# A change to a kernel

A Trainium2 kernel in raw Bass. Each change is traced through the code before it is run; then its result is given, and at the end why.

## The inputs

From the reference program:

~~~python
D_MODEL = 2048
BATCH = 1
SEQ = 256
DEPTH = 2
CHUNK = 64
RMS_EPS = 1e-6
A_HEAD_DIM = 64
A_HEADS = (D_MODEL // 2) // A_HEAD_DIM
A_KV_HEADS = A_HEADS // 4
A_Q_PER_KV = A_HEADS // A_KV_HEADS
A_WIDTH = A_HEADS * A_HEAD_DIM
A_KV_WIDTH = A_KV_HEADS * A_HEAD_DIM
WINDOW = 128
WIN_CHUNKS = WINDOW // CHUNK
BAND = WIN_CHUNKS * CHUNK
GMLP_BLOCK = 128
B_GROUP_DIM = 128
B_GROUPS = (D_MODEL // 2) // B_GROUP_DIM
B_WIDTH = B_GROUPS * B_GROUP_DIM
HYB_IN_WIDTH = A_WIDTH + 2 * A_KV_WIDTH + 2 * B_WIDTH
HYB_MIX_WIDTH = A_WIDTH + B_WIDTH
C_HEAD_DIM = 128
C_HEADS = D_MODEL // C_HEAD_DIM
C_WIDTH = C_HEADS * C_HEAD_DIM
SB_QBLOCK = 128
FFN_HIDDEN = ((8 * D_MODEL // 3 + 255) // 256) * 256
N_EVEN = (DEPTH + 1) // 2
N_ODD = DEPTH // 2
kernel_name = "hybrid_swa_gmlp_stickbreaking_encoder"
_drawn_inputs = setup_inputs
def setup_inputs(seed: int = 0) -> dict:
    key = jax.random.key(seed)
    ks = jax.random.split(key, 20)
    nrm = lambda k, shape, scale: jax.random.normal(k, shape, jnp.float32) * scale
    return {
        "x": nrm(ks[0], (BATCH, SEQ, D_MODEL), 1.0),
        "mixer_norm_w": 1.0 + nrm(ks[1], (DEPTH, D_MODEL), 0.02),
        "ffn_norm_w": 1.0 + nrm(ks[2], (DEPTH, D_MODEL), 0.02),
        "w_ffn_gate": nrm(ks[3], (DEPTH, D_MODEL, FFN_HIDDEN), D_MODEL ** -0.5),
        "w_ffn_up": nrm(ks[4], (DEPTH, D_MODEL, FFN_HIDDEN), D_MODEL ** -0.5),
        "w_ffn_down": nrm(ks[5], (DEPTH, FFN_HIDDEN, D_MODEL), FFN_HIDDEN ** -0.5),
        "hyb_w_in": nrm(ks[6], (N_EVEN, D_MODEL, HYB_IN_WIDTH), D_MODEL ** -0.5),
        "hyb_q_norm_w": 1.0 + nrm(ks[7], (N_EVEN, A_HEAD_DIM), 0.02),
        "hyb_k_norm_w": 1.0 + nrm(ks[8], (N_EVEN, A_HEAD_DIM), 0.02),
        "hyb_sinks": nrm(ks[9], (N_EVEN, A_HEADS), 0.5),
        "hyb_gate_norm_w": 1.0 + nrm(ks[10], (N_EVEN, B_GROUPS, B_GROUP_DIM), 0.02),
        "hyb_w_spatial": nrm(ks[11], (N_EVEN, B_GROUPS, GMLP_BLOCK, GMLP_BLOCK), GMLP_BLOCK ** -0.5),
        "hyb_b_spatial": 1.0 + nrm(ks[12], (N_EVEN, B_GROUPS, GMLP_BLOCK), 0.02),
        "hyb_w_out": nrm(ks[13], (N_EVEN, HYB_MIX_WIDTH, D_MODEL), HYB_MIX_WIDTH ** -0.5),
        "sb_w_qkv": nrm(ks[14], (N_ODD, D_MODEL, 3 * C_WIDTH), D_MODEL ** -0.5),
        "sb_w_out": nrm(ks[15], (N_ODD, C_WIDTH, D_MODEL), C_WIDTH ** -0.5),
    }
def setup_inputs(seed=0):
    import zlib
    import numpy as np
    out = dict(_drawn_inputs(seed))
    spreads = {}
    factors = {'mixer_norm_w': 2.754,
     'ffn_norm_w': 3.141,
     'hyb_q_norm_w': 8.0,
     'hyb_k_norm_w': 8.0,
     'hyb_sinks': 7.168,
     'hyb_gate_norm_w': 7.041,
     'hyb_b_spatial': 6.128}
    for name, (base, spread) in spreads.items():
        noise = np.random.default_rng([zlib.crc32(name.encode()), seed]).standard_normal(out[name].shape)
        drawn = base * np.exp(spread * noise) if base else spread * noise
        out[name] = __import__('jax').numpy.asarray(drawn.astype(out[name].dtype))
    for name, factor in factors.items():
        out[name] = (out[name] * factor).astype(out[name].dtype)
    return out
~~~

## The kernel

This version passes the check below. Parts that the changes do not touch are left out, as marked.

~~~python
from contextlib import ExitStack
import numpy as np
import concourse.bass as bass
import concourse.mybir as mybir
from concourse.alu_op_type import AluOpType as ALU
F32 = mybir.dt.float32
F32R = mybir.dt.float32r
ACTF = mybir.ActivationFunctionType
AX = mybir.AxisListType
P = 128
SEQ = 256
D = 2048
TT = SEQ // P
KT = D // P
# ... lines 15 to 18 left out
A_DIM, A_HEADS, A_KV = 64, 16, 4
A_PER = A_HEADS // A_KV
# ... lines 21 to 25 left out
GRP = CH // P
BLK = 32
QUARTERS = P // BLK
# ... lines 29 to 31 left out
PHASES = [
# ... lines 33 to 36 left out
RING = 4
UNIT = 4
XT_PIECES = [0, 2, 4, 6, 8, 12, KT]
PIECE_AT = {0: 0, 1: 1, 2: 2, 3: 3, 4: 4, 6: 5}
WARM_UP = 14
AHEAD = 2
FOLD_LAG = 8
# ... lines 44 to 51 stand in the diff
def seven_steps(a, b, tiles, order):
    A, B = (lambda k: ("plain", a, k)), (lambda k: ("plain", b, k))
    front = [A(4), A(6), ("outer", a, 0), ("P", -1, 0), B(4), ("corner", b, 0), B(6), ("R", -1, 0), A(8), ("Q", -1, 0), ("outer", a, 2), ("W", a, 0)]
    sums = dict(SUM_AT)
    short = [("outer", a, 0), ("P", -1, 0), ("corner", b, 0), ("R", -1, 0), ("outer", a, 2), ("Q", -1, 0), ("W", a, 0)]
    if order == "opening":
        sums = {8: "P", 10: "R", 13: "W"}
        steps = [A(4), A(6), B(4), B(6), A(8), A(10), B(8), B(10)] + short + [A(12), A(14), B(12), B(14)]
        units = [(a, 4), (b, 4), (a, 8), (b, 8), (a, 0), (b, 0), (a, 12), (b, 12)]
    elif order == "together" and tiles == 12:
        sums = {2: "P", 6: "R", 9: "W"}
        steps = front[:8] + [("outer", a, 2), ("Q", -1, 0), ("W", a, 0), A(8), A(10), B(8), B(10)]
        units = [(a, 4), (b, 0), (a, 0), (b, 4), (a, 8), (b, 8)]
# ... lines 65 to 70 stand in the diff
    return steps, units, sums
class Pair:
# ... lines 73 to 82 stand in the diff
        self.index, self.s, self.c, self.k0, self.kind, self.pair = index, s, c, k0, kind, pair
        self.unit, self.part = unit, k0 % UNIT // 2
        self.slot, self.raw_slot = index % RING, unit % RING
class Iteration:
    def __init__(self, ph, i, base, chunk0, unit0, pair0):
        self.ph, self.i, self.base = ph, i, base
        self.units = [(c, k) for c in range(ph.chunks) for k in range(0, ph.tiles, UNIT)]
        self.paired = ph.name in ("out", "down") or ph.name == "qkv" and i == 0
        self.seven = ph.name == "up"
# ... lines 92 to 100 left out
        steps = [("plain", c, k + 2 * q) for c, k in self.units for q in range(2)]
        of = [None] * len(steps)
        if self.seven or ph.adds:
            steps, of, units = [], [], []
            for a in range(0, ph.chunks, 2):
                plain = ph.name == "out" or a and (ph.renews or ph.n == len(PHASES) - 1)
                if plain:
                    mine = [(c, k) for c, k in self.units if c in (a, a + 1)]
                    steps += [("plain", c, k + 2 * q) for c, k in mine for q in range(2)]
                    of += [None] * (2 * len(mine))
# ... lines 111 to 117 stand in the diff
                of += [pair] * len(pair.steps)
# ... lines 119 to 125 stand in the diff
            for h in mine:
                h.opens, h.closes = h is mine[0], h is mine[-1]
        self.slots = len(self.halves)
        self.ends = [max(h.s for h in self.halves if h.c == c) + 1 for c in range(ph.chunks)]
        self.chunk0 = chunk0
    def unit_of(self, c, k):
        return self.unit0 + self.units.index((c, k - k % UNIT))
    def pair_of(self, c):
# ... lines 134 to 144 stand in the diff
    def pair(self, c):
        return (self.chunk0 + c) % 2
    def fold_at(self, c):
        return self.ends[c] + (2 if self.paired and c == 1 and self.ph.name != "up" else 0)
# ... lines 149 to 157 left out
class Phase:
    def __init__(self, n, sums, taken):
        self.n = n
        self.name, self.count, self.chunks, self.tiles, self.part = PHASES[n]
        self.layer = 0 if n < LAYER1 else 1
# ... lines 163 to 165 left out
        self.before, self.rows0, self.up0, self.read0, self.turn0, self.fold0 = sums
# ... lines 167 to 179 left out
    def fold(self, i):
        return self.fold0 + i
def make_phases():
    out, sums, taken = [], [0] * 6, [0, 0, 0, 0]
    for n in range(len(PHASES)):
        ph = Phase(n, tuple(sums), taken)
# ... lines 186 to 191 left out
ITERATIONS = [it for ph in PH for it in ph.iterations]
HALVES = [(it, h) for it in ITERATIONS for h in it.halves]
UNITS = [(it, u) for it in ITERATIONS for u in range(len(it.units))]
PAIRS = [pair for it in ITERATIONS for pair in it.pairs]
# ... lines 196 to 205 left out
FOLD_AT = ([group_start(g) + 6 + AHEAD for g in range(A_KV)]
           + [it.base + it.fold_at(c) + AHEAD for it in ITERATIONS if it.ph.folds and it.ph.n
              for c in ([1] if it.ph.name == "up" else [c for c in range(3) if QKV[it.i][c][0] != "v"] if it.ph.name == "qkv" else range(it.ph.chunks))])
def splits(F):
    return sum(split for split, _ in FOLDS[:F])
# ... lines 211 to 214 left out
        for it in QKV0 for c in range(3) if QKV[it.i][c][0] == "k"]
# ... lines 216 to 242 left out
def build(nc, x, xT, normw, w_gate, w_up, w_down, w_in, qkw, sinks, gnw, ws, bs, w_out0, w_qkv, w_out1,
          ident, dist, tri, strict, out):
    es = ExitStack()
    with es:
        def sem(name):
            return es.enter_context(nc.semaphore(name))
        def sb(name, shape, dt=F32, ctx=None):
            return (ctx or es).enter_context(nc.sbuf_tensor(name, shape, dt))
        xT_hi = sb("xT_hi", [P, KT, SEQ], F32R)
        xT_lo = sb("xT_lo", [P, KT, SEQ], F32R)
        w_hi = sb("w_hi", [P, RING, 2, CH], F32R)
        w_lo = sb("w_lo", [P, RING, 2, CH], F32R)
# ... lines 255 to 262 left out
        raw = sb("raw", [P, RING, 4, CH])
# ... lines 264 to 276 left out
        step = sb("step", [P, 16])
# ... lines 278 to 281 left out
        sums = sb("sums", [P, TT * A_PER])
# ... lines 283 to 296 left out
            us = sb("us", [P, TT, CH], F32, c0)
            p_folded = sb("p_folded", [P, TT, CH], F32, c0)
            p_spread = sb("p_spread", [P, TT, QUARTERS, P], F32, c0)
# ... lines 300 to 306 stand in the diff
            v1_hi, v1_lo = (sb(n, [P, CH], F32R, c3) for n in ("v1_hi", "v1_lo"))
            v1_2 = sb("v1_2", [P, CH], F32, c3)
            qT1_hi, qT1_lo = (sb(n, [P, GRP, P], F32R, c3) for n in ("qT1_hi", "qT1_lo"))
            kT1_hi, kT1_lo = (sb(n, [P, GRP, SEQ], F32R, c3) for n in ("kT1_hi", "kT1_lo"))
# ... lines 311 to 317 left out
        acc = es.enter_context(nc.psum_tensor("acc", [P, 2, TT, CH], F32))
        turn_zb = es.enter_context(nc.psum_tensor("turn_zb", [P, 4 * CH], F32))
        turn, zb, z1 = turn_zb[:, 0:2 * CH], turn_zb[:, 2 * CH:], turn_zb[:, CH:]
        product = {n: turn_zb[:, q * CH:(q + 1) * CH] for q, n in enumerate((1, 5, 6, 7))}
        FORMS = {"P": (5, 0), "Q": (7, 2), "R": (6, 1)}
# ... lines 323 to 331 left out
        raw_landed = [sem(f"raw_landed{q}") for q in range(RING)]
        xt_hi = sem("xt_hi")
        xt_lo = sem("xt_lo")
        hi_ready = sem("hi_ready")
        lo_ready = sem("lo_ready")
        products_done = sem("products_done")
# ... lines 338 to 342 left out
        fold_done, fold_out, fold_landed, fold_hi, fold_lo = (sem(n) for n in ("fold_done", "fold_out", "fold_landed", "fold_hi", "fold_lo"))
# ... lines 344 to 360 left out
        q_added = sem("q_added")
        sum_made, first_taken, corr_made, hid_made = sem("sum_made"), sem("first_taken"), sem("corr_made"), sem("hid_made")
        s_made, s_rounded, s_split = sem("s_made"), sem("s_rounded"), sem("s_split")
        sm_made, sm_rounded, sm_split, x_corrected = sem("sm_made"), sem("sm_rounded"), sem("sm_split"), sem("x_corrected")
        SMALL = [(ident_sb[:], ident), (tri_sb[:], tri), (strict_sb[:], strict), (dist_sb[:, 0, :], dist[:, 0:P]),
                 (dist_sb[0:CHUNK, 1, :], dist[0:CHUNK, P + CHUNK:2 * P + CHUNK]), (dist_sb[CHUNK:P, 1, :], dist[CHUNK:P, 2 * P:3 * P]),
                 (sinks_sb[:], sinks), (bs_sb[:], bs), (qkw_sb[:, 0:2], qkw), (gnw_sb[:], gnw),
                 (wsT[0:CHUNK], ws[0:CHUNK]), (wsT[CHUNK:P, :, CHUNK:P], ws[CHUNK:P, :, CHUNK:P])]
# ... lines 369 to 381 stand in the diff
            return (m_hi, m_lo) if ph.name in ("out", "down") else (xT_hi, xT_lo)
        u_col, g_col = A_W + 2 * A_KVW, A_W + 2 * A_KVW + B_W
# ... lines 384 to 416 left out
        def _(sp):
            def load_x(piece):
                k0, k1 = XT_PIECES[piece:piece + 2]
                sp.dma_start(xT_raw[:, k0:k1, :], xT[:, k0:k1, :]).then_inc(xt_landed[piece], 16)
            def unit(it, n):
                ph, u = it.ph, it.unit0 + n
                c, k0 = it.units[n]
# ... lines 424 to 443 left out
        def _(pool):
# ... lines 445 to 447 left out
            pool.wait_ge(hi_ready, 9)
            for dst, src in SMALL:
                pool.dma_start(dst, src).then_inc(small_landed, 16)
            def bounce(F):
# ... lines 452 to 460 left out
                else:
                    back = spread[:, F % 2, :, :, :]
                    if F >= A_KV + 2:
                        split, g = FOLDS[F - 2]
                        if split:
                            pool.wait_ge(fold_lo, splits(F - 2) + 1)
# ... lines 467 to 471 left out
            def bounce_weights(g):
# ... lines 473 to 477 left out
                if g:
                    pool.wait_ge(turned, QKV0[0].ph.turn(g - 1) + 1)
# ... lines 480 to 503 stand in the diff
                pool.dma_start(out.rearrange("(t p) d -> p t d", p=P)[:, :, c * CH:(c + 1) * CH],
                               x_sb[:, :, c * CH:(c + 1) * CH]).then_inc(stored, 16)
            pool.wait_ge(stored, 16 * (D // CH - 1))
        @block.scalar
        def _(act):
# ... lines 509 to 518 left out
            def half(it, h):
                if h.index in PIECE_AT:
# ... lines 521 to 524 left out
                    for k in range(*XT_PIECES[piece:piece + 2]):
                        ins = nc.scalar.activation(xT_hi[:, k, :], xT_raw[:, k, :], ACTF.Copy, scale=normw_sb[:, 0, k:k + 1])
                    ins.then_inc(xt_hi, 1)
# ... lines 528 to 541 stand in the diff
                    if scale is None:
                        ins = nc.scalar.activation(d, s, ACTF.Copy)
                    else:
                        ins = nc.scalar.activation(d, s, ACTF.Copy, scale=scale[n])
# ... lines 546 to 554 left out
            def take_root(name):
                r, n = ROOT[name], roots_per(name)
                log_and_exp()
                act.wait_ge(root_var, r + 1)
                nc.scalar.activation(log[:, 0:n], var[:, 0:n], ACTF.Ln).then_inc(root_log, 1)
                act.wait_ge(root_log, r + 1)
# ... lines 561 to 568 stand in the diff
                for c in range(it.ph.chunks):
                    if t == it.ends[c]:
                        if it.pairs and c >= it.pairs[0].a:
                            act.wait_ge(corr_made, (it.pair_of(c) or it.pairs[-1]).n + 1)
                        for tt in range(TT):
                            act.wait_ge(x_added, 2 * (before * (D // CH) + c) + tt + 1)
                            nc.scalar.activation(zb[:, tt * CH:(tt + 1) * CH], x_sb[:, tt, c * CH:(c + 1) * CH], ACTF.Square,
                                                 accum_out=squares[:, tt, c:c + 1]).then_inc(squared, 1)
                    if t == it.take_at(c):
                        F = it.ph.fold(c)
# ... lines 579 to 583 left out
            def in_work(t):
                ph = PH[0]
                if 3 <= t <= 6:
                    nc.scalar.activation(xt_squares[t - 3], xT_raw[:, 4 * t - 12:4 * t - 8, :].rearrange("p k t -> p (k t)"),
                                         ACTF.Square).then_inc(xt_squared, 1)
                if t == 9:
                    take_root("x")
                if t == 12:
                    act.wait_ge(acc_read, 2)
                    nc.scalar.activation(sq[:, :, 0:A_KVW], kv[:, :, 0:A_KVW], ACTF.Square).then_inc(a_squared, 1)
                    take_root("k")
                if t == 13:
# ... lines 596 to 598 left out
                    nc.scalar.activation(v2[CHUNK:P, 1, :], kv[0:CHUNK, 1, A_KVW:], ACTF.Copy).then_inc(v_ready, 1)
# ... lines 600 to 611 left out
                for b in range(2):
                    if t == G_AT[b]:
                        act.wait_ge(acc_read, 2 * (3 + 2 * b) + 2)
                        nc.scalar.activation(gs[:, :, :], gs[:, :, :], ACTF.Gelu_apprx_tanh).then_inc(g_gelu, 1)
                        other_table()
                    if t == G_AT[b] + 1:
# ... lines 618 to 620 left out
                        nc.scalar.activation(sq[:, :, :], gs[:, :, :], ACTF.Square).then_inc(a_squared, 1)
                    if t == G_AT[b] + 2:
                        take_root(f"g{b}")
                    if t == U_AT[b]:
                        act.wait_ge(acc_read, 2 * (4 + 2 * b) + 2)
                        nc.scalar.activation(us[:, :, :], us[:, :, :], ACTF.Gelu_apprx_tanh).then_inc(u_gelu, 1)
# ... lines 627 to 637 left out
                for g in range(A_KV):
                    s = group_start(g)
                    if t - s in EXP_AT:
                        log_and_exp()
                        act.wait_ge(top_ready, g + 1)
                        for n in EXP_AT[t - s]:
                            a = att[:, n // A_PER, n % A_PER, :]
                            nc.scalar.activation(a, a, ACTF.Exp, bias=neg_top[:, n:n + 1], accum_out=sums[:, n:n + 1])
                        if n == TT * A_PER - 1:
# ... lines 647 to 666 stand in the diff
                        act.wait_ge(products_done, 2 * (it.base + pair.summed))
                        nc.scalar.activation(corr[:, 0, :], product[1], ACTF.Copy).then_inc(first_taken, 1)
            def up_work(it, t):
                ph, i = it.ph, it.i
                first_product(it, t)
                if t == it.ends[0] + 1:
# ... lines 673 to 677 left out
                    else:
                        nc.scalar.activation(hid[:, :, :], hid[:, :, :], ACTF.Silu).then_inc(silu_done, 1)
                    other_table()
                if t == it.take_at(1):
                    F = ph.fold(i)
# ... lines 683 to 685 left out
            def qkv_chunks(it, t):
                ph = it.ph
                for c, (name, g) in enumerate(QKV[it.i]):
                    if name == "v":
                        if t == it.ends[c]:
                            if g:
                                act.wait_ge(turned, ph.turn(g - 1) + 1)
                            for tt, v in enumerate((v1_hi, v1_2)):
                                act.wait_ge(products_done, 2 * it.last_half(c) + tt + 1)
                                nc.scalar.activation(v[:, :], acc[:, it.pair(c), tt, :], ACTF.Copy, scale=rstd[:, tt:tt + 1]).then_inc(v_rounded, 1)
                    elif t == it.split_at(c):
                        q = name == "q"
                        F = ph.fold(2 * g + (not q))
# ... lines 699 to 742 left out
        def _(dve):
            links = [0]
            def link(ins):
                links[0] += 1
                ins.then_inc(dve_chain, 1)
                dve.wait_ge(dve_chain, links[0])
            def half(it, h):
                if h.index in PIECE_AT:
                    piece = PIECE_AT[h.index]
                    dve.wait_ge(xt_hi, piece + 1)
                    for k in range(*XT_PIECES[piece:piece + 2]):
                        ins = nc.vector.scalar_tensor_tensor(out=xT_lo[:, k, :], in0=xT_raw[:, k, :], scalar=normw_sb[:, 0, k:k + 1],
                                                             in1=f32(xT_hi[:, k, :]), op0=ALU.mult, op1=ALU.subtract)
                    ins.then_inc(xt_lo, 1)
# ... lines 757 to 800 stand in the diff
                link(nc.vector.tensor_tensor(forms[:, 0], a21, a22, ALU.subtract))
                link(nc.vector.tensor_tensor(forms[:, 1], a11, forms[:, 0], ALU.subtract))
# ... lines 803 to 809 stand in the diff
                link(nc.vector.tensor_tensor(corr[:, 2, :], corr[:, 0, :], product[6], ALU.subtract))
                link(nc.vector.tensor_tensor(corr[:, 1, :], product[7], corr[:, 2, :], ALU.add))
                nc.vector.tensor_tensor(corr[:, 2:4, :], product[5].unsqueeze(1).to_broadcast([P, TT, CH]), corr[:, 2:0:-1, :],
                                        ALU.subtract).then_inc(corr_made, 1)
            def residual_ready(ph, c):
                if ph.before == 0:
                    dve.wait_ge(x_landed, 16)
                else:
                    dve.wait_ge(x_added, 2 * ((ph.before - 1) * (D // CH) + c) + 2)
                    dve.wait_ge(squared, 2 * ph.rows0 * (D // CH))
            def corrected(ph, pair, c):
# ... lines 821 to 823 left out
                nc.vector.tensor_tensor(xs, xs, corr[:, 2 * (c % 2):2 * (c % 2) + TT, :], ALU.add).then_inc(x_corrected, TT)
# ... lines 825 to 858 left out
            def fold(F, src):
                dve.wait_ge(fold_out, 16 * F)
                for tt in range(TT):
                    ins = nc.vector.transpose((p_folded if F < A_KV else folded)[:, tt, :].rearrange("p (b k t) -> p b k t", b=QUARTERS, k=GRP),
                                              src[:, tt, :].rearrange("p (k b j) -> p b k j", k=GRP, b=QUARTERS))
                ins.then_inc(fold_done, 1)
# ... lines 865 to 878 left out
            def leave(it, c):
# ... lines 880 to 884 left out
                elif ph.name == "qkv":
# ... lines 886 to 888 left out
                    elif name == "k":
                        dve.wait_ge(fold_done, ph.fold(2 * g) + 1)
                        evacuate(it, c, qk1)
                elif it.seven:
                    dve.wait_ge(corr_made, it.pairs[0].n + 1)
                    if c == 0:
                        dve.wait_ge(products_done, 2 * it.last_half(0) + TT)
                        nc.vector.tensor_tensor(hid[:, :, :], acc[:, it.pair(0), :, :], corr[:, 0:TT, :], ALU.add).then_inc(acc_read, TT)
                        return
                    dve.wait_ge(products_done, 2 * it.last_half(1) + TT)
                    nc.vector.tensor_tensor(corr[:, TT:, :], acc[:, it.pair(1), :, :], corr[:, TT:, :], ALU.add).then_inc(acc_read, TT)
# ... lines 900 to 913 left out
                else:
                    residual_ready(ph, c)
                    for tt in range(TT):
                        if it.pair_of(c):
                            dve.wait_ge(x_corrected, 4 * BACK_PAIRS.index(it.pair_of(c)) + 2 * (c % 2) + tt + 1)
                        dve.wait_ge(products_done, 2 * it.last_half(c) + tt + 1)
                        xs = x_sb[:, tt, c * CH:(c + 1) * CH]
# ... lines 921 to 930 stand in the diff
                    for c in (pair.a, pair.b):
                        if t == pair.summed + (c % 2 if it.ph.tiles == KT else 0):
                            corrected(it.ph, pair, c)
                before, row, name = residual_of(it.ph)
                if row is None:
                    return
                for c in range(it.ph.chunks):
                    if t == it.fold_at(c):
                        dve.wait_ge(x_added, 2 * (before * (D // CH) + c) + 2)
                        fold(it.ph.fold(c), x_sb[:, :, c * CH:(c + 1) * CH])
                    if t == it.take_at(c):
                        F = it.ph.fold(c)
# ... lines 943 to 951 left out
            def in_work(t):
                ph = PH[0]
                if 5 <= t <= 7:
# ... lines 955 to 957 left out
                    nc.vector.tensor_tensor(xt_squares[0], xt_squares[0], xt_squares[t - 4], ALU.add).then_inc(xt_summed, 1)
                if t == 9:
                    dve.wait_ge(xt_ssq, 1)
                    nc.vector.tensor_scalar(var[:, 0:TT], zb[:, :].rearrange("p (b c) -> p b c", b=TT)[:, :, 0], 1.0 / D, EPS,
                                            ALU.mult, ALU.add).then_inc(root_var, 1)
# ... lines 963 to 1074 left out
            def qkv_chunks(it, t):
                ph = it.ph
                for c, (name, g) in enumerate(QKV[it.i]):
# ... lines 1078 to 1084 left out
                    F = ph.fold(2 * g + (not q))
# ... lines 1086 to 1094 left out
            def qkv_groups(ph, t):
                for g, zt in enumerate(Z_AT):
# ... lines 1097 to 1122 left out
                    if t == W_FOLD_AT[g]:
# ... lines 1124 to 1127 left out
                        second = work[:, 0:8 * P].rearrange("p (k o b j) -> p o b k j", k=GRP, o=2, b=QUARTERS)
                        first = work[:, 8 * P:].rearrange("p (k b j) -> p b k j", k=GRP, b=QUARTERS)
# ... lines 1130 to 1163 left out
        def _(pe):
# ... lines 1165 to 1178 left out
            def half(it, h):
# ... lines 1180 to 1183 left out
                if h.index == len(HALVES) - 1:
                    pe.wait_ge(lo_ready, h.index + 1)
                    for tt in range(TT):
                        dst, at = acc[:, it.pair(h.c), tt, :], slice(tt * P, (tt + 1) * P)
# ... lines 1188 to 1197 left out
                pe.wait_ge(hi_ready, h.index + 1)
                for tt in range(TT):
                    if h.opens and it.chunk0 + h.c >= 2:
                        pe.wait_ge(*evacuated(*CHUNKS[it.chunk0 + h.c - 2], tt))
                    dst, at = acc[:, it.pair(h.c), tt, :], slice(tt * P, (tt + 1) * P)
# ... lines 1203 to 1206 left out
                pe.wait_ge(lo_ready, h.index + 1)
                for tt in range(TT):
                    dst, at = acc[:, it.pair(h.c), tt, :], slice(tt * P, (tt + 1) * P)
                    for k in range(2):
                        ins = nc.tensor.matmul(dst, hi[:, h.k0 + k, at], w_lo[:, h.slot, k, :], start=False, stop=h.closes and k == 1)
                    ins.then_inc(products_done, 1)
            def seventh(it, h, hi, lo):
                def tile(k, tt):
                    return hi[:, k, tt * P:(tt + 1) * P], lo[:, k, tt * P:(tt + 1) * P]
# ... lines 1216 to 1230 stand in the diff
                        pe.wait_ge(corr_made, n)
# ... lines 1232 to 1238 stand in the diff
                for k, (dst, (sh, sl), start, stop) in enumerate(made):
                    wh = w_hi[:, h.slot, k, :]
                    nc.tensor.matmul(dst, sh, wh, start=start, stop=False)
                    nc.tensor.matmul(dst, sl, wh, start=False, stop=False)
                pe.wait_ge(lo_ready, h.index + 1)
# ... lines 1244 to 1258 left out
            def three(dst, lhs, rhs, start=True, stop=True, shared=False):
# ... lines 1260 to 1262 left out
            def in_work(t):
                ph = PH[0]
                if t == 9:
                    pe.wait_ge(xt_summed, 3)
                    pe.wait_ge(cleared, 2)
                    for tt in range(TT):
                        for k in range(4):
                            at = k * SEQ + tt * P
# ... lines 1271 to 1293 left out
                for g in range(A_KV):
                    s = group_start(g)
                    if t == s:
# ... lines 1297 to 1301 left out
                        for T in range(TT):
                            for c in range(2):
                                for j in range(A_PER):
                                    o, at = 64 * (j % 2), (j % 2) * CH + T * SEQ + (j // 2) * P
# ... lines 1306 to 1321 left out
            def qkv_groups(ph, t):
                for g, zt in enumerate(Z_AT):
                    if t == zt:
# ... lines 1325 to 1328 left out
                        for h in range(4):
                            at = h * SEQ
                            three(z1[:, at:at + SEQ], (qT1_hi[:, h, :], qT1_lo[:, h, :]), (kT1_hi[:, h, :], kT1_lo[:, h, :]),
                                  start=at % CH == 0, stop=h % 2 == 1, shared=True)
                        for h in range(4):
                            at = (8 + h) * P
                            ins = nc.tensor.matmul(z1[:, at:at + P], qT1_1[:, h, :], kT1_1[:, h, :], start=h == 0, stop=h == 3, skip_group_check=True)
                        ins.then_inc(z_done, 1)
                    if t == PV_AT[g]:
# ... lines 1338 to 1341 left out
                        for h in range(4):
                            o, col = turn[:, h * SEQ:(h + 1) * SEQ], slice(h * C_DIM, (h + 1) * C_DIM)
                            part = slice(h * SEQ, (h + 1) * SEQ)
                            three(o, (v1_hi[:, col], v1_lo[:, col]), (part_hi[:, part], part_lo[:, part]), stop=False)
                            second = w_spread[:, 2, :, :].rearrange("p a (k r) -> p k a r", k=GRP)[:, h]
# ... lines 1347 to 1404 left out
~~~

## The check

Each version is built for the chip and then run in the instruction-level simulator with its race detector on. The run must end, and the outputs must be finite and agree with the reference within bounds. A version can fail by a data race, a semaphore race, a deadlock, NaN or inf, wrong values, a read of memory that it has not written, or a refusal by the build. The simulator fills memory that was never written with NaN and refuses most reads of bytes that still belong to an earlier tile.

## Change 1, to the kernel above

~~~diff
--- before.py
+++ after.py
@@ -44,8 +44,10 @@
 SHORT_LAG = 6
 Z_LAG = 8
 Q_LAG = 13
-LATE_FOLD_LAG = 10
-SUMS = "PRW"
+LATE_FOLD_LAG = 12
+SUMS = "PRWprw"
+SINGLES = "prwqc"
+GROUPS = {"outer": 1, "P": 5, "p": 5, "R": 6, "r": 6, "Q": 7, "q": 7}
 SUM_AT = {2: "P", 6: "R", 10: "W"}
 BACK_LAG = 10
 X_FORMS_AT = 28
@@ -65,6 +67,11 @@
     elif order == "together":
         steps = front + [A(10), B(8), B(10), A(12), A(14), B(12), B(14)]
         units = [(a, 4), (b, 0), (a, 0), (b, 4), (a, 8), (b, 8), (a, 12), (b, 12)]
+    elif order == "three":
+        sums = {2: "P", 6: "R", 9: "W", 13: "p", 15: "r", 16: "w"}
+        steps = [A(8), A(10), ("outer", a, 0), ("P", -1, 0), B(8), ("corner", b, 0), ("outer", a, 2), ("R", -1, 0), B(10), ("Q", -1, 0), ("W", a, 0),
+                 ("outer", a, 4), A(6), B(6), ("p", -1, 4), A(12), ("r", -1, 4), ("w", a, 4), ("q", -1, 4), A(14), ("c", b, 4), B(12), B(14)]
+        units = [(a, 8), (a, 0), (b, 0), (b, 8), (a, 4), (b, 4), (a, 12), (b, 12)]
     else:
         steps = front + [A(k) for k in range(10, tiles, 2)] + [B(k) for k in range(8, tiles, 2)]
         units = [(a, 4), (b, 0), (a, 0), (b, 4)] + [(a, k) for k in range(8, tiles, UNIT)] + [(b, k) for k in range(8, tiles, UNIT)]
@@ -73,10 +80,21 @@
     def __init__(self, n, it, a, tiles, first, order):
         self.n, self.it, self.a, self.b, self.first = n, it, a, a + 1, first
         self.steps, self.units, sums = seven_steps(a, a + 1, tiles, order)
-        self.q_sum_at = it.base + first + min(sums)
+        self.q_sum_at = {"Q": it.base + first + min(sums)}
+        if order == "three":
+            self.q_sum_at["q"] = it.base + first + min(s for s, form in sums.items() if form == "p")
         self.sums = {first + s: form for s, form in sums.items()}
         self.done = first + max(s for s, step in enumerate(self.steps) if step[0] != "plain") + 1
-        self.summed = first + max(s for s, step in enumerate(self.steps) if step[0] in ("outer", "P", "Q", "R")) + 1
+        self.summed = first + max(s for s, step in enumerate(self.steps) if step[0] in GROUPS) + 1
+        self.single = order == "three"
+    def group(self, h):
+        mine = [self.first + s for s, step in enumerate(self.steps) if GROUPS.get(step[0]) == GROUPS[h.kind]]
+        return h.s == mine[0], h.s == mine[-1]
+    def sum_count(self, form):
+        before = sum(len(pair.sums) for pair in PAIRS[:self.n])
+        return before + [self.sums[s] for s in sorted(self.sums)].index(form) + 1
+    def q_count(self, form):
+        return sum(1 + pair.single for pair in PAIRS[:self.n]) + "Qq".index(form) + 1
 QKV = [[("q", 0), ("k", 0), ("v", 0)], [("q", 1), ("k", 1), ("v", 1)], [("q", 2), ("k", 2), ("q", 3)], [("k", 3), ("v", 2), ("v", 3)]]
 class Half:
     def __init__(self, index, s, c, k0, unit, kind="plain", pair=None):
@@ -111,7 +129,7 @@
                     units += mine
                     continue
                 opening = ph.name == "up" and ph.part == 0 and i == 0
-                order = "opening" if opening else "alone" if self.seven or a else "together"
+                order = "opening" if opening else "three" if self.seven else "alone" if a else "together"
                 pair = Pair(pair0 + len(self.pairs), self, a, ph.tiles, len(steps), order)
                 self.pairs.append(pair)
                 steps += pair.steps
@@ -119,7 +137,7 @@
                 units += pair.units
             self.units = units
         self.unit0 = unit0
-        homes = [c if c >= 0 else of[s].b if kind == "Q" else of[s].a for s, (kind, c, k) in enumerate(steps)]
+        homes = [c if c >= 0 else of[s].b if kind in "Qq" else of[s].a for s, (kind, c, k) in enumerate(steps)]
         self.halves = [Half(base + s, s, c, k, self.unit_of(homes[s], k), kind, of[s]) for s, (kind, c, k) in enumerate(steps)]
         for c in range(ph.chunks):
             mine = [h for h in self.halves if h.c == c]
@@ -134,11 +152,11 @@
         return next((pair for pair in self.pairs if c in (pair.a, pair.b)), None)
     def release(self, u):
         c, k = self.units[u - self.unit0]
-        last = max(h.s for h in self.halves if h.kind in ("plain", "outer", "corner") and h.c == c and h.k0 - h.k0 % UNIT == k)
-        if k == 0 and self.pair_of(c):
-            last = max(last, max(t for t, form in self.pair_of(c).sums.items() if form in ("PR" if c % 2 else "PW")))
-            if c % 2:
-                last = max(last, max(h.s for h in self.halves if h.kind == "Q" and h.pair is self.pair_of(c)))
+        last = max(h.s for h in self.halves if h.unit == u and h.kind not in SUMS)
+        pair = self.pair_of(c)
+        if pair and (k == 0 or k == 4 and pair.single):
+            readers = ("PR" if c % 2 else "PW") if k == 0 else ("pr" if c % 2 else "pw")
+            last = max(last, max(t for t, form in pair.sums.items() if form in readers))
         return self.base + last
     def last_half(self, c):
         return self.base + self.ends[c] - 1
@@ -300,7 +318,8 @@
         with ExitStack() as c2:
             hid = sb("hid", [P, TT, CH], F32, c2)
             tsum = sb("tsum", [P, 2, 2, CH], F32, c2)
-            s_hi, s_lo, sm_hi, sm_lo = (sb(n, [P, 4, 2, P], F32R, c2) for n in ("s_hi", "s_lo", "sm_hi", "sm_lo"))
+            s_hi, s_lo = (sb(n, [P, 4, 3, P], F32R, c2) for n in ("s_hi", "s_lo"))
+            sm_hi, sm_lo = (sb(n, [P, 4, 2, P], F32R, c2) for n in ("sm_hi", "sm_lo"))
             corr = sb("corr", [P, 2 * TT, CH], F32, c2)
         with ExitStack() as c3:
             qk1 = sb("qk1", [P, TT, CH], F32, c3)
@@ -369,13 +388,21 @@
         def f32(ap):
             return ap.bitcast(F32)
         def source(h):
+            if h.kind in "prw":
+                return tsum[:, 1, int(h.kind == "r"):int(h.kind == "r") + 1, :]
             if h.kind in SUMS:
                 return tsum[:, 0, :, :]
             if h.kind == "Q":
                 return raw[:, h.raw_slot, 0::2, :]
+            if h.kind in "qc":
+                return raw[:, h.raw_slot, int(h.kind == "c"):int(h.kind == "c") + 1, :]
             if h.kind == "corner":
                 return raw[:, h.raw_slot, 1::2, :]
             return raw[:, h.raw_slot, 2 * h.part:2 * h.part + 2, :]
+        def flat_sums(width):
+            return tsum[:, 1, :, :].rearrange("p k n -> p (k n)")[:, 0:width]
+        def form_sums(quads):
+            return flat_sums(4 * P * quads).rearrange("p (f k t) -> p f k t", f=4, k=quads)
         def flat_forms(s):
             return s[:, :, :, :].rearrange("p f k t -> p (f k t)")
         def lhs(ph):
@@ -480,24 +507,26 @@
                 for b in range(QUARTERS):
                     pool.dma_start(w_spread[b * BLK:(b + 1) * BLK].rearrange("j t a r -> j (t a) r"),
                                    w_blocks[:, :, b * P:(b + 1) * P].rearrange("t (a j) r -> j (t a) r", a=QUARTERS)).then_inc(w_landed, 16)
-            def add_q(pair):
-                slot = pair.it.unit_of(pair.b, 0) % RING
-                pool.wait_ge(sum_made, len(SUMS) * pair.n + 1)
-                pool.dma_start(raw[:, slot, 0::2, :], raw[:, slot, 1::2, :], accum_op=ALU.add).then_inc(q_added, 16)
+            def add_q(pair, form):
+                slot, end = pair.it.unit_of(pair.b, 0 if form == "Q" else 4) % RING, UNIT if form == "Q" else 2
+                pool.wait_ge(sum_made, pair.sum_count("P" if form == "Q" else "p"))
+                pool.dma_start(raw[:, slot, 0:end:2, :], raw[:, slot, 1:end:2, :], accum_op=ALU.add).then_inc(q_added, 16)
             qk0 = QKV0[0].ph.fold(0)
             weights_follow = {qk0 + 2: 0, qk0 + 3: 1, qk0 + 7: 2}
             for F in range(len(FOLDS)):
                 if F == qk0 + 8:
                     bounce_weights(3)
                 for pair in PAIRS:
-                    if (FOLD_AT[F - 1] if F else 0) < pair.q_sum_at <= FOLD_AT[F]:
-                        add_q(pair)
+                    for form, at in pair.q_sum_at.items():
+                        if (FOLD_AT[F - 1] if F else 0) < at <= FOLD_AT[F]:
+                            add_q(pair, form)
                 bounce(F)
                 if F in weights_follow:
                     bounce_weights(weights_follow[F])
             for pair in PAIRS:
-                if pair.q_sum_at > FOLD_AT[-1]:
-                    add_q(pair)
+                for form, at in pair.q_sum_at.items():
+                    if at > FOLD_AT[-1]:
+                        add_q(pair, form)
             base = 2 * (D // CH) * (RESIDUALS - 1)
             for c in range(D // CH - 1):
                 pool.wait_ge(x_added, base + 2 * c + 2)
@@ -528,14 +557,14 @@
                 if h.index in (0, 2):
                     act.wait_ge(first_landed[h.unit], 16)
                 elif h.kind in SUMS:
-                    act.wait_ge(sum_made, len(SUMS) * h.pair.n + SUMS.index(h.kind) + 1)
-                elif h.kind == "Q":
-                    act.wait_ge(q_added, 16 * h.pair.n + 16)
+                    act.wait_ge(sum_made, h.pair.sum_count(h.kind))
+                elif h.kind in "Qq":
+                    act.wait_ge(q_added, 16 * h.pair.q_count(h.kind))
                 elif h.part == 0 or h.index in (1, 3):
                     act.wait_ge(raw_landed[h.raw_slot], 16 * (h.unit // RING + 1))
                 if h.index >= RING:
                     act.wait_ge(products_done, 2 * (h.index - RING) + 2)
-                nc.scalar.activation(w_hi[:, h.slot, :, :], source(h), ACTF.Copy).then_inc(hi_ready, 1)
+                nc.scalar.activation(w_hi[:, h.slot, 0:1 if h.kind in SINGLES else 2, :], source(h), ACTF.Copy).then_inc(hi_ready, 1)
             def take_hi(K, dst, src, scale=None):
                 act.wait_ge(turned, K + 1)
                 for n, (d, s) in enumerate(zip(dst, src)):
@@ -561,8 +590,8 @@
                 nc.scalar.activation(root[:, 0:n], log[:, 0:n], ACTF.Exp, scale=-0.5).then_inc(root_y, 1)
             def residual(it, t):
                 first_product(it, t)
-                if it.ph.name == "out" and t == X_FORMS_AT:
-                    round_forms(it.ph)
+                if it.ph.name == "out" and t in (X_FORMS_AT, X_FORMS_AT + 2):
+                    round_forms(it.ph, t > X_FORMS_AT)
                 before, row, name = residual_of(it.ph)
                 if row is None:
                     return
@@ -647,20 +676,21 @@
                             nc.scalar.activation(sink_e[:, :], sink_e[:, :], ACTF.Exp).then_inc(exp_done, 1)
                     if t == s + TO_V:
                         take_hi(ph.turn(0, IN_TURN[f"o{g}"]), [by_tokens(m_hi, g, o) for o in range(2)], [heads_out(o) for o in range(2)])
-            def round_forms(ph):
+            def round_forms(ph, single):
                 layer = ph.layer
-                act.wait_ge(s_made, layer + 1)
+                act.wait_ge(s_made, 2 * layer + single + 1)
                 if layer:
                     last = [pair for pair in PAIRS if pair.it.ph.name == "up" and not pair.it.ph.layer][-1]
                     act.wait_ge(products_done, 2 * (last.it.base + last.done))
-                nc.scalar.activation(flat_forms(s_hi), tsum[:, 1, :, :].rearrange("p k n -> p (k n)"), ACTF.Copy).then_inc(s_rounded, 1)
+                quads = slice(2, 3) if single else slice(0, 2)
+                nc.scalar.activation(s_hi[:, :, quads, :], form_sums(quads.stop - quads.start), ACTF.Copy).then_inc(s_rounded, 1)
             def round_back_forms(ph):
                 d = BACKS.index(ph)
                 act.wait_ge(sm_made, d + 1)
                 if d:
                     last = BACKS[d - 1].iterations[0].pairs[-1]
                     act.wait_ge(products_done, 2 * (last.it.base + last.done))
-                nc.scalar.activation(flat_forms(sm_hi), tsum[:, 1, :, :].rearrange("p k n -> p (k n)"), ACTF.Copy).then_inc(sm_rounded, 1)
+                nc.scalar.activation(flat_forms(sm_hi), tsum[:, 0, :, :].rearrange("p k n -> p (k n)"), ACTF.Copy).then_inc(sm_rounded, 1)
             def first_product(it, t):
                 for pair in it.pairs:
                     if t == pair.summed:
@@ -757,44 +787,50 @@
                 if h.pair and h.s in h.pair.sums:
                     weight_sum(it, h.pair, h.pair.sums[h.s])
                 dve.wait_ge(hi_ready, h.index + 1)
-                nc.vector.tensor_tensor(w_lo[:, h.slot, :, :], source(h), f32(w_hi[:, h.slot, :, :]), ALU.subtract).then_inc(lo_ready, 1)
+                wide = slice(0, 1 if h.kind in SINGLES else 2)
+                nc.vector.tensor_tensor(w_lo[:, h.slot, wide, :], source(h), f32(w_hi[:, h.slot, wide, :]), ALU.subtract).then_inc(lo_ready, 1)
             def weight_sum(it, pair, form):
-                n = pair.n
-                gate, up = it.unit_of(pair.a, 0), it.unit_of(pair.b, 0)
-                even, odd = slice(0, UNIT, 2), slice(1, UNIT, 2)
-                first, second = raw[:, up % RING, even, :], raw[:, up % RING, odd, :]
-                if form == "P":
+                k0 = 4 if form in "prw" else 0
+                gate, up = it.unit_of(pair.a, k0), it.unit_of(pair.b, k0)
+                first, second = (raw[:, up % RING, o:(2 if k0 else UNIT):2, :] for o in range(2))
+                ours, other = (raw[:, gate % RING, o:(2 if k0 else UNIT):2, :] for o in range(2))
+                made = (tsum[:, 1, 0:1, :], tsum[:, 1, 1:2, :], tsum[:, 1, 0:1, :]) if k0 else (tsum[:, 0, :, :],) * 3
+                if form in "Pp":
                     for u in (gate, up):
                         dve.wait_ge(raw_landed[u % RING], 16 * (u // RING + 1))
-                    out_to, a, b = tsum[:, 0, :, :], raw[:, gate % RING, even, :], first
-                elif form == "R":
-                    dve.wait_ge(sum_made, len(SUMS) * n + 1)
-                    out_to, a, b = tsum[:, 0, :, :], tsum[:, 0, :, :], second
+                    out_to, a, b = made[0], ours, first
+                elif form in "Rr":
+                    dve.wait_ge(sum_made, pair.sum_count("p" if k0 else "P"))
+                    out_to, a, b = made[1], made[0], second
                 else:
-                    dve.wait_ge(sum_made, len(SUMS) * n + 2)
-                    out_to, a, b = tsum[:, 0, :, :], tsum[:, 0, :, :], raw[:, gate % RING, odd, :]
+                    dve.wait_ge(sum_made, pair.sum_count("r" if k0 else "R"))
+                    out_to, a, b = made[2], made[1], other
                 nc.vector.tensor_tensor(out_to, a, b, ALU.add).then_inc(sum_made, 1)
-            def make_forms(ph):
-                dve.wait_ge(fold_lo, splits(ph.fold(0)) + 1)
+            def make_forms(ph, single):
+                quads, k0 = (1, UNIT) if single else (2, 0)
+                dve.wait_ge(fold_lo, splits(ph.fold(single)) + 1)
                 dve.wait_ge(dve_took, ph.turn0)
                 dve.wait_ge(act_took, ph.turn0)
-                x = tsum[:, 0, :, :].rearrange("p k n -> p (k n)").rearrange("p (k t) -> p k t", k=UNIT)
-                forms = tsum[:, 1, :, :].rearrange("p k n -> p (k n)").rearrange("p (f k t) -> p f k t", f=4, k=2)
-                a11, a21 = (x[:, 0:UNIT:2, tt * P:(tt + 1) * P] for tt in range(TT))
-                a12, a22 = (x[:, 1:UNIT:2, tt * P:(tt + 1) * P] for tt in range(TT))
-                link(nc.vector.tensor_tensor(x, f32(xT_hi[:, 0:UNIT, :]), f32(xT_lo[:, 0:UNIT, :]), ALU.add))
+                if single:
+                    dve.wait_ge(s_split, 2 * ph.layer + 1)
+                x = tsum[:, 0, :, :].rearrange("p k n -> p (k n)")[:, 0:2 * quads * SEQ].rearrange("p (k t) -> p k t", k=2 * quads)
+                forms = form_sums(quads)
+                a11, a21 = (x[:, 0:2 * quads:2, tt * P:(tt + 1) * P] for tt in range(TT))
+                a12, a22 = (x[:, 1:2 * quads:2, tt * P:(tt + 1) * P] for tt in range(TT))
+                link(nc.vector.tensor_tensor(x, f32(xT_hi[:, k0:k0 + 2 * quads, :]), f32(xT_lo[:, k0:k0 + 2 * quads, :]), ALU.add))
                 nc.vector.tensor_tensor(forms[:, 2], a11, a21, ALU.subtract)
                 link(nc.vector.tensor_tensor(forms[:, 0], a21, a22, ALU.subtract))
                 link(nc.vector.tensor_tensor(forms[:, 1], a11, forms[:, 0], ALU.subtract))
                 nc.vector.tensor_tensor(forms[:, 3], a12, forms[:, 1], ALU.subtract).then_inc(s_made, 1)
-            def split_forms(ph):
-                dve.wait_ge(s_rounded, ph.layer + 1)
-                nc.vector.tensor_tensor(s_lo[:, :, :, :].rearrange("p f k t -> p (f k t)"), tsum[:, 1, :, :].rearrange("p k n -> p (k n)"),
-                                        f32(s_hi[:, :, :, :]).rearrange("p f k t -> p (f k t)"), ALU.subtract).then_inc(s_split, 1)
+            def split_forms(ph, single):
+                dve.wait_ge(s_rounded, 2 * ph.layer + single + 1)
+                quads = slice(2, 3) if single else slice(0, 2)
+                nc.vector.tensor_tensor(s_lo[:, :, quads, :], form_sums(quads.stop - quads.start), f32(s_hi[:, :, quads, :]),
+                                        ALU.subtract).then_inc(s_split, 1)
             def make_back_forms(ph, F):
                 dve.wait_ge(fold_landed, 16 * QUARTERS * (F + 1))
                 x = spread_tiles(F)
-                forms = tsum[:, 1, :, :].rearrange("p k n -> p (k n)").rearrange("p (f k a t) -> p f k a t", f=4, k=2, t=BLK)
+                forms = tsum[:, 0, :, :].rearrange("p k n -> p (k n)").rearrange("p (f k a t) -> p f k a t", f=4, k=2, t=BLK)
                 a11, a21 = (x[:, 0:UNIT:2, QUARTERS * tt:QUARTERS * (tt + 1), :] for tt in range(TT))
                 a12, a22 = (x[:, 1:UNIT:2, QUARTERS * tt:QUARTERS * (tt + 1), :] for tt in range(TT))
                 nc.vector.tensor_tensor(forms[:, 2], a11, a21, ALU.subtract)
@@ -803,7 +839,7 @@
                 nc.vector.tensor_tensor(forms[:, 3], a12, forms[:, 1], ALU.subtract).then_inc(sm_made, 1)
             def split_back_forms(ph):
                 dve.wait_ge(sm_rounded, BACKS.index(ph) + 1)
-                nc.vector.tensor_tensor(flat_forms(sm_lo), tsum[:, 1, :, :].rearrange("p k n -> p (k n)"), f32(flat_forms(sm_hi)),
+                nc.vector.tensor_tensor(flat_forms(sm_lo), tsum[:, 0, :, :].rearrange("p k n -> p (k n)"), f32(flat_forms(sm_hi)),
                                         ALU.subtract).then_inc(sm_split, 1)
             def corrections(pair):
                 dve.wait_ge(first_taken, pair.n + 1)
@@ -921,10 +957,10 @@
                         nc.vector.tensor_tensor(xs, acc[:, it.pair(c), tt, :], xs, ALU.add).then_inc(x_added, 1)
             def residual(it, t):
                 if it.ph.name == "out":
-                    if t == X_FORMS_AT:
-                        make_forms(it.ph)
-                    if t == X_FORMS_AT + 1:
-                        split_forms(it.ph)
+                    if t in (X_FORMS_AT, X_FORMS_AT + 2):
+                        make_forms(it.ph, t > X_FORMS_AT)
+                    if t in (X_FORMS_AT + 1, X_FORMS_AT + 3):
+                        split_forms(it.ph, t > X_FORMS_AT + 1)
                 for pair in it.pairs:
                     if t == pair.summed:
                         corrections(pair)
@@ -1216,15 +1252,23 @@
                 back, a, b = it.ph.adds, it.pair(h.pair.a), it.pair(h.pair.b)
                 def form(f, k):
                     return ((sm_hi if back else s_hi)[:, f, k, :], (sm_lo if back else s_lo)[:, f, k, :])
+                start, stop = h.pair.group(h) if h.kind in GROUPS else (False, False)
                 if h.kind == "outer":
-                    made = [(product[1], tile(h.k0, 0), h.k0 == 0, h.k0 == 2), (acc[:, a, 0, :], tile(h.k0 + 1, 0), False, False)]
+                    made = [(product[1], tile(h.k0, 0), start, stop), (acc[:, a, 0, :], tile(h.k0 + 1, 0), False, False)]
                 elif h.kind == "corner":
                     made = [(acc[:, b, 0, :], form(3, k), False, False) for k in range(2)]
+                elif h.kind == "c":
+                    made = [(acc[:, b, 0, :], form(3, 2), False, False)]
                 elif h.kind == "W":
                     made = [(acc[:, a, 1, :], tile(2 * k + 1, 1), False, False) for k in range(2)]
+                elif h.kind == "w":
+                    made = [(acc[:, a, 1, :], tile(UNIT + 1, 1), False, False)]
+                elif h.kind in "prq":
+                    n, f = FORMS[h.kind.upper()]
+                    made = [(product[n], form(f, 2), start, stop)]
                 else:
                     n, f = FORMS[h.kind]
-                    made = [(product[n], form(f, k), k == 0, k == 1) for k in range(2)]
+                    made = [(product[n], form(f, k), start and k == 0, stop and k == 1) for k in range(2)]
                 if h.kind == "outer" and h.k0 == 0:
                     n = h.pair.n
                     if n:
@@ -1232,7 +1276,7 @@
                     if back:
                         pe.wait_ge(sm_split, BACKS.index(it.ph) + 1)
                     else:
-                        pe.wait_ge(s_split, it.ph.layer + 1)
+                        pe.wait_ge(s_split, 2 * it.ph.layer + 2)
                 if h.kind == "Q":
                     pe.wait_ge(squared, 2 * (D // CH) * (1, 3)[it.ph.layer])
                 pe.wait_ge(hi_ready, h.index + 1)
~~~

### Trace

1. Hunks in order.
- Constants: `LATE_FOLD_LAG` goes from 10 to 12; `SUMS`, `SINGLES` and `GROUPS` gain lower-case kinds.
- `seven_steps`: a new order "three" of 23 steps and 8 units.
- `Pair`: `q_sum_at` becomes a dict; `group`, `sum_count` and `q_count` are added.
- Iteration: the order choice, `homes` and `release` change.
- Buffers: `s_hi`/`s_lo` go from 2 to 3 quads.
- `source`, `form_sums`: p, r, w sit in `tsum[:, 1]`; q, c are single rows of `raw`.
- Pool: `add_q` takes a form.
- ACT `half`: waits use the counts; single width for `w_hi`.
- ACT: `round_forms` is called twice; back forms move to `tsum[:, 0]`.
- DVE: the same moves in `half`, `weight_sum`, `make_forms`, `split_forms`.
- PE `seventh`: c, w, p, r, q; start/stop flags by group; `s_split` at 2*layer+2.

2. The step table for "three", a=0, b=1: 0 A8, 1 A10, 2 outer0, 3 P, 4 B8, 5 corner, 6 outer2, 7 R, 8 B10, 9 Q, 10 W, 11 outer4, 12 A6, 13 B6, 14 p, 15 A12, 16 r, 17 w, 18 q, 19 A14, 20 c, 21 B12, 22 B14. Sums run at 2 P, 6 R, 9 W, 13 p, 15 r, 16 w. The chunks open with A8 and B8 and close with A14 and B14, so ends are 20 and 23. `summed` is 18+1 = 19, before the first chunk leaves.

3. PSUM flags. For `product[1]` the group is outer0, outer2, outer4: start at outer0, stop at outer4. For `product[5]` it is P (start on k=0) and p (stop). R/r and Q/q go likewise to banks 6 and 7. Each product is one 512-column bank, so no start clears another group's bits. `acc` is written with start False after A8 and B8 have opened it. The flags hold.

4. Could a sum overwrite `tsum` too soon? R at 6 overwrites P after DVE has waited `hi_ready` for step 3. Sum w at 16 overwrites `tsum[:, 1, 0]`, whose ACT reader, step 14, was confirmed by the same wait. Sum r reads p after `pair.sum_count("p")` is waited for. ACT for p, r, w waits `sum_count(h.kind)`. With six sums per such pair the counts are consecutive, so these are closed.

5. Raw slots, with unit0 a multiple of 4 for illustration: (a,8)→0, (a,0)→1, (b,0)→2, (b,8)→3, (a,4)→0, (b,4)→1, (a,12)→2, (b,12)→3. `release` for (a,0) is max(6, sums P and W at 9) = 9, so (b,4) may be loaded after step 9. For (b,0) it is 9 (Q); for (b,4) it is 20 (c). No reader is missed, and each load is allowed before the step that needs it.

6. Does each ACT reader know that its unit has landed? The chain in ACT `half` is: index 0 or 2; `h.kind in SUMS`; `h.kind in "Qq"`; then `elif h.part == 0 or h.index in (1, 3):` with `act.wait_ge(raw_landed[h.raw_slot], 16 * (h.unit // RING + 1))`. The part is `k0 % UNIT // 2`. A half of part 1 takes no such wait and relies on an earlier part-0 half of the same unit.
- (a,8): A8 (part 0) precedes A10. Good.
- (a,0): outer0 precedes outer2. Good.
- (b,0): corner, part 0, waits; Q comes after.
- (b,8): B8 precedes B10.
- (a,4): outer4, part 0, at 11 precedes A6 at 12.
- (b,4): the first ACT reader is B6 at step 13, k0=6, part 6%4//2 = 1. No part-0 half of (b,4) is earlier; q is at 18 and c at 20.

7. Does something else order B6 on ACT? The remaining wait there is `products_done` at 2*(index−4)+2, meaning step 9's products. That frees the w slot and at most says that slot 1's old contents were consumed; it says nothing of the load's arrival. Step 11's wait is on the semaphore of (a,4), `raw_landed[0]`; (b,4) uses `raw_landed[1]`. The load of (a,4) is issued before that of (b,4), so the one landing does not prove the other.

8. DVE's p sum at s=13 does wait `raw_landed` for both `gate` and `up`. It stands in DVE's own stream, though, and ACT's first wait on that sum is at step 14, after B6's hi has been issued. DVE's lo for 13 comes after `hi_ready` and cannot order the hi. `first_product` runs at t=19, too late. Thus `nc.scalar.activation(w_hi[:, h.slot, 0:2, :], source(h), ...)` reads `raw[:, 1, 2:4, :]` while the DMA into the same slot, permitted only after step 9, may still be writing. The old "front" put B(4) before B(6), which supplied this wait; the new order drops B4.

9. The remaining places, briefly. In `add_q` "q" adds row 1 into row 0 of (b,4), after the p sum has read row 0; r and c read row 1, B6 rows 2 and 3, so no overlap. `make_forms` second call waits `s_split`, and that split waited `s_rounded`, so the forms are free to overwrite. `s_hi` and `s_lo` grow by 2 KiB per partition each; the total cannot be formed. The lines that count `products_done` in `seventh` for one-product halves are left out. Placement of the back forms in `tsum[:, 0]` depends on lines that are left out.

10. Weighing. The missing landing wait recurs in every "three" iteration, that is, up iterations other than the opening ones. Nothing orders the ACT read at B6 against the DMA write of (b,4), whatever the timing. The race detector should report it at the first such iteration. Stale weights in the slot would be the value symptom, met later. The forecast is a data race on `raw` between the weight load and ACT.

Verdict before the run: it fails with a data race (chance of passing: 6 in 100).

### Result

The version failed with a data race.

~~~text
RaceCondition: Single-core race (core 0)
READ(raw) without proper synchronization with prior op WRITE(raw) that updates raw_landed1 to 240, but this READ only waited on raw_landed1 >= 224. The prior op is SDMA packets on HWDGE queue of SP (qSPDynamicHW) engines 0,1,2,3,4,5,6,7,8,9,10,11,12,13,14,15 (#65 on engine 0).
Prior Instruction I-171 :  SP DMACopy wait:S[lo_ready]>=117 out=[dt.float32@raw_set+2048:[[8192, 128], [512, 4], [1, 512]]] in=[dt.float32@in_w_up_set+2884096:[[5632, 128], [720896, 4], [1, 512]]] queue=qSPDynamicHW mode=Copy oob_is_err=True cce_op=AluOpType.bypass single_packet=False ant_dge_precooked=True  update:S[raw_landed1]+=16
Current Instruction I-1894 : ACT Activation wait:S[products_done]>=234 out=[dt.float32r@w_hi_set:[[4096, 128], [1, 1024]]] in=[dt.float32@raw_set+3072:[[8192, 128], [1, 1024]], 0, 1, 0] func=ActivationFunctionType.Copy  update:S[hi_ready]++1
~~~

## Trying a fix

Steps 6 to 8 found it. The READ is B6's `w_hi` activation: 234 is 2*(120-4)+2, half 120, base 107 plus step 13. Offset 3072 is slot 1, rows 2 and 3. The WRITE is unit 57, (b,4), landing at 16*15 = 240; ACT knows only 224.

~~~diff
--- before.py
+++ after.py
@@ -561,5 +561,5 @@
                 elif h.kind in "Qq":
                     act.wait_ge(q_added, 16 * h.pair.q_count(h.kind))
-                elif h.part == 0 or h.index in (1, 3):
+                elif h.part == 0 or h.index in (1, 3) or h is next(g for g in it.halves if g.unit == h.unit and g.kind not in SUMS):
                     act.wait_ge(raw_landed[h.raw_slot], 16 * (h.unit // RING + 1))
                 if h.index >= RING:
~~~

B6 is the first non-sum half of (b,4), so ACT now waits `raw_landed[1]` at 240 before the read, and DVE's low part follows through `hi_ready`. The load needs only `lo_ready` 117, which earlier halves supply, so the wait makes no cycle. The next load into that slot waits for step 20, so its increments come after this wait. The risk left is a hidden fault in the later steps, such as the product counts or the back forms in `tsum[:, 0]`. Chance of passing: 73 in 100.

The patched version passed the check.

The run confirms that the landing wait at B6 removes the reported race and that no second fault shows in the check; the patched version was not run on a chip. It cures the fault: ACT now waits for the load that it reads. All of change 1 stays. What it gives up is only ACT passing B6 before (b,4) has landed. The printed orders show no other unit whose first ACT reader lacks such a wait.

## Why change 1 failed

The deciding rule is from the Trainium skill's DMA page: only the full semaphore increment says that the data has landed. Each engine needs that wait, or something else that orders it behind the load, before its own first read. In the passing kernel `B(4)` stood before `B(6)`, so the test on part 0 happened to catch the first reader. A chip could read old or partly landed weights; not run.

The trace in hindsight. The forecast was right. Step 6 decided it, and steps 7 and 8 ruled out `products_done`, the landing of (a,4) and DVE's own wait as cover. Step 1 says that `SINGLES` and `GROUPS` gain kinds, but the diff adds both as new constants. The slot and the release after step 9 are borne out by the message. Step 9 left the `products_done` count of one-product halves and the back forms in `tsum[:, 0]` to lines that are not printed; the patched version passed the check with both unchanged. Step 10 says that the fault recurs in every such iteration; the message shows one.

To carry over. When a change reorders the readers of a loaded buffer, find for each load the first reader on each engine and check that this reader's own branch waits for the load, or that something else orders it behind the load; a wait tied to a fixed part of the buffer no longer covers the first read once another part is read first.
